# A change to a kernel

A Trainium2 kernel in Tile. Each change is traced through the code before it is run; then its result is given, and at the end why.

## The inputs

From the reference program:

~~~python
D_MODEL = 2048
BATCH = 1
SEQ = 256
DEPTH = 1
CHUNK = 64
N_META = 16
Q_BLOCK = 128
EPS = 1e-6
D_SSM = D_MODEL // 2
SSM_GROUP = 16
N_SSM_GROUPS = D_SSM // SSM_GROUP
SSM_STATE = 64
DT_MIN = 1e-3
DT_MAX = 1e-1
MLA_HEADS = 8
QK_NOPE = 128
QK_ROPE = 64
V_HEAD = 128
Q_LORA = 512
KV_LORA = 256
D_ATTN = MLA_HEADS * V_HEAD
ROPE_BASE = 10000.0
D_MIX = D_SSM + D_ATTN
D_IN = D_SSM + Q_LORA + KV_LORA + QK_ROPE
D_FF = 5504
CONV_W = 3
_first_inputs = first_inputs
_narrow_inputs = first_inputs
DEPTH_2 = 2
HEAD_DIM = 128
N_MIXERS = 4
HEADS_PER_MIXER = D_MODEL // HEAD_DIM // N_MIXERS
GROUP_WIDTH = HEADS_PER_MIXER * HEAD_DIM
MIX_WIDTH = N_MIXERS * GROUP_WIDTH
ROPE_THETA = 500000.0
ROPE_FRACTION = 4
NSA_KV_WIDTH = HEAD_DIM
NSA_CMP_BLOCK = 32
NSA_CMP_STRIDE = 16
NSA_CMP_HIDDEN = 256
NSA_SLC_BLOCK = 64
NSA_TOPK = 16
NSA_LOCAL_BLOCKS = 2
NSA_WINDOW = 512
DIFF_QK_DIM = HEAD_DIM // 2
D_FF_2 = 5632
CONV_WIDTH = 3
NEG_INF = -1e30
FORCE_SCORE = 1e9
def setup_inputs(seed=0):
    out = dict(first_inputs(seed))
    for name, value in second_inputs(seed + 1).items():
        if name != "x":
            out[name + "_2"] = value
    return out
def setup_inputs(seed=0):
    import zlib
    import numpy as np
    out = dict(_drawn_inputs(seed))
    spreads = {}
    factors = {'lam_re': 3.229,
     'norm_mix_pre_2': 8.0,
     'norm_mix_post_2': 8.0,
     'norm_mlp_pre_2': 8.0,
     'norm_mlp_post_2': 8.0,
     'nsa_pe_k_2': 8.0,
     'nsa_pe_v_2': 8.0,
     'nsa_cmp_k1_2': 8.0,
     'nsa_cmp_k2_2': 8.0,
     'nsa_cmp_v1_2': 8.0,
     'nsa_cmp_v2_2': 7.11,
     'fox_forget_bias_2': 8.0,
     'diff_lambda_2': 8.0,
     'diff_norm_2': 64.0,
     'mlp_conv_b_2': 28.234}
    for name, (base, spread) in spreads.items():
        noise = np.random.default_rng([zlib.crc32(name.encode()), seed]).standard_normal(out[name].shape)
        drawn = base * np.exp(spread * noise) if base else spread * noise
        out[name] = jnp.asarray(drawn.astype(out[name].dtype))
    for name, factor in factors.items():
        out[name] = (out[name] * factor).astype(out[name].dtype)
    return out
~~~

## The kernel

This version passes the check below. Parts that the changes do not touch are left out, as marked.

~~~python
import math
from collections import deque
from contextlib import ExitStack
import numpy as np
import concourse.bass as bass
import concourse.tile as tile
from concourse import mybir
import concourse._compat as _compat
def _quiet(msg, *args, **kwargs):
    kwargs.pop("level", None)
_compat.warn_once_per_call_stack = _quiet
_compat.log.warn_once_per_call_stack = _quiet
# ... lines 13 to 15 left out
OP = mybir.AluOpType
# ... lines 17 to 19 left out
NEG = -1e30
D = 2048
L = 272
LQ = 258
S = 256
CB = 16
NP1 = 43
NP2 = 44
# ... lines 28 to 64 left out
    return np.ascontiguousarray(np.stack(out), dtype=np.float32)
# ... lines 66 to 70 left out
A_SEQ = [0, 3, 1, 2]
# ... lines 72 to 102 left out
    return np.ascontiguousarray(np.stack(out), dtype=np.float32)
# ... lines 104 to 110 left out
def _consts1():
# ... lines 112 to 127 left out
    mm = np.full((128, 128), NEG, f)
# ... lines 129 to 131 left out
    return np.ascontiguousarray(np.concatenate([C, Sn, R.T, mA, mB, mm, iota], 1), dtype=f)
C1 = dict(cos=(0, 272), sin=(272, 544), R=(544, 672), mask=(672, 1088), mm=(1088, 1216), iota=(1216, 1488))
def _consts2():
# ... lines 135 to 137 left out
    parts = []
# ... lines 139 to 143 left out
    for t in range(2):
        nk = 128 * (t + 1)
        kk = nk - 1 - np.arange(nk)
# ... lines 147 to 178 left out
    at, off = {}, 0
    for n, a in parts:
        at[n] = (off, off + a.shape[1])
        off += a.shape[1]
    return np.ascontiguousarray(np.concatenate([a for _, a in parts], 1), dtype=f), at
_C2, C2 = _consts2()
def layout(i):
# ... lines 186 to 197 left out
    cw = np.concatenate([i["conv_w"][0], i["conv_b"]], 0)
# ... lines 199 to 214 left out
    for l in range(2):
        g2.append(np.concatenate([_cols(i[n][l]) for n in (
            "norm_mix_pre_2", "norm_mix_post_2", "norm_mlp_pre_2", "norm_mlp_post_2", "diff_norm_2")], 1))
# ... lines 218 to 222 left out
        cw = np.concatenate([i["mlp_conv_w_2"][l], i["mlp_conv_b_2"][l][None]], 0)
# ... lines 224 to 232 left out
class _Model:
    def __init__(self):
        self.wr, self.rd, self.alias = {}, {}, {}
    def keys(self, ap):
# ... lines 237 to 239 left out
        lo = ap.offset % pitch if pitch > 1 else ap.offset
        hi = lo
# ... lines 242 to 247 left out
    def run(self, clk, eng, outs, ins, cost, done=60.0):
# ... lines 249 to 268 left out
        self.model, self.pool, self.name, self.bufs, self.n = model, pool, name, bufs, {}
    def tile(self, shape, dt, name, bufs=None):
        t = self.pool.tile(shape, dt, name=name, **({} if bufs is None else dict(bufs=bufs)))
        c = self.n.get(name, 0)
        self.n[name] = c + 1
        self.model.alias[t.name] = (self.name, name, c % (bufs or self.bufs))
        return t
class _Engine:
    def __init__(self, k, eng, name):
        self.k, self.eng, self.name = k, eng, name
        self.clk = 0.0
        self.set = None
    def cost(self, name, out, ins, kw, a):
# ... lines 282 to 292 left out
        c += 93.0 * sum(not isinstance(kw.get(x, 0.0), (int, float)) for x in ("scale", "bias", "accum_out"))
# ... lines 294 to 298 left out
    def __getattr__(self, name):
        f = getattr(self.eng, name)
        def call(out, *a, **kw):
# ... lines 302 to 304 left out
            if name == "tensor_tensor_reduce":
                outs.append(ins.pop())
# ... lines 307 to 309 left out
class _Side:
    def __init__(self, gen):
        self.gen, self.ready, self.done = gen, 0.0, False
class Kern:
    NRAW = 5
    NQ = 8
    def __init__(self, ctx, tc, A, out, parts, taps):
        self.ctx, self.tc, self.nc, self.A, self.out, self.taps = ctx, tc, tc.nc, A, out, taps or {}
        nc = self.nc
        self.t = 0.0
        self.sides = []
        self.model = _Model()
        self.V = _Engine(self, nc.vector, "V")
        self.G = _Engine(self, nc.gpsimd, "G")
# ... lines 324 to 329 stand in the diff
        per = A["w2"].shape[0] // 2
        for l in range(2):
            if "l%d" % l in parts:
                for u in range(per):
                    units.append((A["w2"][l * per + u], 1088 if 8 <= u < 12 else 2048))
        self.units = units
        self.nl = self.ns = self.np = 0
        self.raws, self.ready = {}, deque()
        p = self.keep = self.pool("keep")
        self.X = p.tile([128, 16, L], F32, name="X")
        self.xp = self.pool("xp")
        self.xh, self.xl = [None] * 16, [None] * 16
        self.ident = p.tile([128, 128], F32, name="ident")
        self.ones = p.tile([128, 2], F32, name="ones")
        self.mhalf = p.tile([128, 4], F32, name="mhalf")
        self.wraw = self.pool("wraw", self.NRAW)
        self.wh = self.pool("wh", self.NQ)
        self.wl = self.pool("wl", self.NQ)
        self.work = self.pool("work", 2)
# ... lines 349 to 351 left out
        self.B = [self.P2[b // 2][:, b % 2] for b in range(8)]
    def pool(self, name, bufs=1, st=None, **kw):
        return _Pool(self.model, (st or self.ctx).enter_context(self.tc.tile_pool(name=name, bufs=bufs, reuse_waits="tile", **kw)), name, bufs)
    def slot(self, name, c, dt=F32R):
        pool = self.xp if name[0] == "x" else self.yp
        return pool.tile([128, L], dt, name="%s%d" % (name, c))
    def newx(self, c):
        self.xh[c], self.xl[c] = self.slot("xh", c), self.slot("xl", c)
        return self.xh[c], self.xl[c]
# ... lines 361 to 379 left out
    def side(self, gen):
        s = _Side(gen)
        self.sides.append(s)
        return s
    def run_until(self, cond):
        while not cond():
            self.pump()
            if not cond():
                self.t += 100
    def after(self, *engines, extra=150):
        return max([e.clk for e in engines]) + extra - self.t
    def mm(self, out, lhsT, rhs, start=True, stop=True, n=None, **kw):
        n = n or out.shape[-1]
        c = max(107.0, n / 2.4) * (4 if lhsT.dtype == F32 else 1)
        if "tile_position" in kw:
            c /= 4
        self.t = self.model.run(self.t, "P", [out], [lhsT, rhs], c)
        self.nc.tensor.matmul(out, lhsT, rhs, start=start, stop=stop, skip_group_check=True, **kw)
# ... lines 398 to 401 left out
    def load_ahead(self, upto):
        while self.nl < min(upto, 2 * len(self.units)):
# ... lines 404 to 406 left out
            r = self.wraw.tile([128, 1024], F32, name="wr")
            self.nc.sync.dma_start(r[:, :F], ap[:, j * F:(j + 1) * F])
            self.dclk = self.model.run(self.dclk, "D", [r[:, :F]], [], 1.43 * F, 1900.0)
            self.raws[self.nl] = (r, F)
            self.nl += 1
    def split(self):
        u, j = divmod(self.ns, 2)
        if u >= 2 * len(self.units):
            return False
        self.load_ahead(u + self.NRAW)
        r, F = self.raws[u]
        f = F // 2
        h = self.wh.tile([128, 512], F32R, name="wh")
        l = self.wl.tile([128, 512], F32R, name="wl")
        src = r[:, j * f:(j + 1) * f]
        self.H.activation(h[:, :f], src, AF.Copy)
        self.V.tensor_tensor(l[:, :f], src, h[:, :f].bitcast(F32), OP.subtract)
        self.ready.append((h, l))
        self.ns += 1
        if j == 1:
# ... lines 427 to 436 stand in the diff
        self.t = self.model.run(self.t, "P", [acc], [wh, wl, xh, xl], 3 * max(109.0, n / 2.4))
        nc.tensor.matmul(acc, wh, xh, start=start, stop=False, skip_group_check=True)
        nc.tensor.matmul(acc, wl, xh, start=False, stop=False, skip_group_check=True)
        nc.tensor.matmul(acc, wh, xl, start=False, stop=stop, skip_group_check=True)
    def acc4(self, b, n):
        if n > 256:
            return [self.B[b + a][:, :n] for a in range(4)]
# ... lines 444 to 449 stand in the diff
            h, l = self.next()
            xh, xl = xs(k)
            for a in range(4):
                c = slice(a * 128, a * 128 + 128)
                self.mm3(acc[a], h[:, c], l[:, c], xh, xl,
# ... lines 455 to 473 stand in the diff
            h, l = self.next()
            for t in range(2):
                ts = slice(t * 128, t * 128 + 128)
                self.mm3(acc[t], xh[k][:, ts], xl[k][:, ts], h[:, :f], l[:, :f], k == 0, k == 15)
            self.pump()
        return acc
    def split_act(self, hi, lo, src, gain):
        if gain is None:
            self.H.activation(hi, src, AF.Copy)
            self.V.tensor_tensor(lo, src, hi.bitcast(F32), OP.subtract)
        else:
            self.H.activation(hi, src, AF.Copy, scale=gain)
            self.V.scalar_tensor_tensor(lo, src, gain, hi.bitcast(F32), OP.mult, OP.subtract)
    def square(self, acc, src, first, eng=None):
        if first:
# ... lines 489 to 510 stand in the diff
    def now(self, gen):
        s = _Side(gen)
        while not s.done:
            self._step(s)
            if not s.done and not callable(s.ready):
                self.t = max(self.t, s.ready)
    def start(self):
        nc = self.nc
        nc.vector.memset(self.ones, 1.0)
        nc.vector.memset(self.mhalf, -0.5)
    def block1(self):
        nc, A = self.nc, self.A
        V, G, H = self.V, self.G, self.H
# ... lines 524 to 526 left out
        for c in range(4):
            (nc.sync if c % 2 == 0 else nc.scalar).dma_start(self.X[:, 4 * c:4 * c + 4], hT[:, 4 * c:4 * c + 4])
# ... lines 529 to 532 left out
        gn = dict(mix=g[:, 0:16], ffn=g[:, 16:32], fin=g[:, 32:48], qa=g[:, 48:52], kva=g[:, 52:54],
# ... lines 534 to 547 left out
        Xf = self.X.rearrange("p c n -> p (c n)")
        vv = Xf[:, 0:3072].rearrange("p (t n) -> p t n", t=3)
        qpe = Xf[:, 3072:3072 + 4 * LQ].rearrange("p (a n) -> p a n", a=4)
        kn, qn = [None] * 8, [None] * 8
        kpe = sp.tile([128, L], F32, name="kpe")
        rB = sp.tile([128, L], F32, name="rB1")
        acc0 = self.work.tile([128, L], F32, name="acc")
        def chunk(c):
            xc = self.X[:, c]
            self.split_act(*self.newx(c), xc, gn["mix"][:, c:c + 1])
            self.square(acc0, xc, c == 0)
        state = dict(u=0, s5=0, c=0)
        def pre(i):
            while state["c"] < min(16, 2 * i + 4):
                chunk(state["c"])
                state["c"] += 1
        xs272 = lambda k, a: (self.xh[k], self.xl[k])
        xs258 = lambda k, a: (self.xh[k][:, 14:L], self.xl[k][:, 14:L])
        tg = [0]
        def banks():
            tg[0] ^= 1
            return [self.B[2 * tg[0]], self.B[2 * tg[0] + 1]]
        s5 = self.side(self.s5(sp, sp2, s5p, cc, u, ysm, gn, state))
        two = lambda ap: ap.rearrange("p (j r) -> p r j", r=2)
# ... lines 572 to 578 stand in the diff
        for t in range(0, 8, 2):
            acc = [b[:, :L] for b in banks()]
            self.pair(acc, 16, xs272, pre if t == 0 else None)
            if t == 0:
                ev["first"] = self.side(first_evac(acc))
            else:
                if t == 2:
                    self.run_until(lambda: ev["first"].done)
                for a in range(2):
                    V.tensor_tensor(two_(u[t + a]), two(acc[a]), two(rB), OP.mult)
                state["u"] = t + 2
        accq = self.work.tile([128, L], F32, name="acc")
        qa_ = [(self.slot("yh", 8 + c), self.slot("yl", 8 + c)) for c in range(4)]
        qah = lambda c: (qa_[c][0][:, :LQ], qa_[c][1][:, :LQ])
        for t in range(0, 4, 2):
            acc = [b[:, :LQ] for b in banks()]
            self.pair(acc, 16, xs258)
            for a in range(2):
                raw = self.work.tile([128, L], F32, name="ra")[:, :LQ]
                V.tensor_tensor(raw, acc[a], rB[:, 14:L], OP.mult)
                self.square(accq[:, :LQ], raw, t + a == 0)
                self.split_act(*qah(t + a), raw, gn["qa"][:, t + a:t + a + 1])
# ... lines 601 to 607 stand in the diff
        acc = [b[:, :L] for b in banks()]
        self.pair(acc, 16, xs272)
        for a in range(2):
            raw = self.work.tile([128, L], F32, name="ra")
# ... lines 612 to 618 stand in the diff
            for kk in range(4):
                k = 4 * i + kk
                c = slice(kk * 128, kk * 128 + 128)
                self.mm3(acc, h[:, c], l[:, c], self.xh[k], self.xl[k], k == 0, k == 15)
            self.pump()
        V.tensor_tensor(kpe, acc, rB, OP.mult)
        def rope(dst, n, c0):
            yield self.after(V)
            bank = self.B[7][:, :n]
            self.mm(bank, cc["R"], dst)
            a = self.work.tile([128, L], F32, name="ra")[:, :n]
            V.tensor_tensor(a, bank, cc["sin"][:, c0:c0 + n], OP.mult)
            G.tensor_tensor(dst, dst, cc["cos"][:, c0:c0 + n], OP.mult)
            V.tensor_tensor(dst, dst, a, OP.add)
        ropes = [self.side(rope(kpe, L, 0))]
        xq = lambda k, a: qah(k)
        for t in range(0, 12, 2):
            acc = [b[:, :LQ] for b in banks()]
            self.pair(acc, 4, xq)
            if t == 0:
                self.run_until(lambda: sq_.done)
            for a in range(2):
                if t < 8:
                    qn[t + a] = self.slot("xl", 8 + t + a, F32)
                dst = qn[t + a][:, :LQ] if t < 8 else qpe[:, t - 8 + a]
                V.tensor_tensor(dst, acc[a], rqB[:, :LQ], OP.mult)
                if t >= 8:
                    ropes.append(self.side(rope(dst, LQ, 14)))
        xk = lambda k, a: kvh(k)
        for t in range(0, 8, 2):
            acc = [b[:, :L] for b in banks()]
            self.pair(acc, 2, xk)
            if t == 0:
                self.run_until(lambda: sk_.done)
            for a in range(2):
                kn[t + a] = self.slot("xh", 8 + t + a, F32)
                V.tensor_tensor(kn[t + a], acc[a], rkB, OP.mult)
        wid = (128, 128, 16)
        for hf in range(2):
            accs = [self.B[b] for b in ((0, 1, 2) if hf == 0 else (3, 0, 1))]
            for k in range(2):
                h, l = self.next()
                kh, kl = kvh(k)
                for t in range(3):
                    ts = slice(128 * t, 128 * t + wid[t])
                    self.mm3(accs[t][:wid[t], :], kh[:, ts], kl[:, ts], h, l, k == 0, k == 1)
                self.pump()
            for t in range(3):
                w = wid[t]
                H.activation(vv[:w, t, hf * 512:hf * 512 + 512], accs[t][:w, :], AF.Copy, scale=rkt[:w, t:t + 1])
        self.run_until(lambda: all(r.done for r in ropes))
# ... lines 670 to 676 stand in the diff
        xo = lambda base: (lambda k, a: (yh[base + k][:, :LQ], yl[base + k][:, :LQ]))
        for t in range(0, 16, 2):
            acc = [b[:, :LQ] for b in banks()]
            self.pair(acc, 8, xo(8))
            if t == 0:
                self.run_until(lambda: sb_.done)
            for a in range(2):
                tmp = self.work.tile([128, L], F32, name="ra")[:, :LQ]
                xc = self.X[:, t + a, 14:L]
                V.tensor_tensor(tmp, acc[a], rbB[:, :LQ], OP.mult)
                G.tensor_tensor(xc, xc, tmp, OP.add)
        self.run_until(lambda: s5.done)
        acca = self.work.tile([128, L], F32, name="acc")[:, :LQ]
        def gsplit(c):
            a, b = self.newx(c)
            H.activation(ysm[c], ysm[c], AF.Gelu_apprx_tanh)
            self.split_act(a[:, :LQ], b[:, :LQ], ysm[c][:, 14:L], None)
        state["c"] = 0
        def gpre(i):
            while state["c"] < min(8, i + 3):
                gsplit(state["c"])
                state["c"] += 1
        for gq in range(2):
            acc = self.s4(4 * gq, range(8), lambda k: (self.xh[k][:, :LQ], self.xl[k][:, :LQ]), LQ, gpre if gq == 0 else None)
            for a in range(4):
                j = 4 * gq + a
                sg = self.work.tile([128, L], F32, name="ra")[:, :LQ]
                H.activation(sg, acc[a], AF.Sigmoid, bias=gn["bglu"][:, j:j + 1])
                ya = self.work.tile([128, L], F32, name="ra")[:, :LQ]
                V.tensor_tensor(ya, sg, ysm[j][:, 14:L], OP.mult)
                yh[j] = self.slot("yl", 4) if j == 0 else self.slot("yh", j - 1)
                yl[j] = self.slot("yh", 7) if j == 0 else self.slot("yl", j - 1 if j < 5 else j)
# ... lines 709 to 715 stand in the diff
            self.pair(acc, 8, xo(0))
            if t == 0:
                self.run_until(lambda: sa_.done)
            for a in range(2):
                c = t + a
                tmp = self.work.tile([128, L], F32, name="ra")[:, :LQ]
                xc = self.X[:, c, 14:L]
                V.tensor_tensor(tmp, acc[a], raB[:, :LQ], OP.mult)
                V.tensor_tensor(xc, xc, tmp, OP.add)
                self.square(accf, xc, c == 0)
                a_, b_ = self.newx(c)
                self.split_act(a_[:, :LQ], b_[:, :LQ], xc, gn["ffn"][:, c:c + 1])
        mx.close()
        ff = ExitStack()
        fp = self.pool("f1", 1, ff)
        fp2 = self.pool("f1b", 2, ff)
        hh = fp.tile([128, NP1, S], F32, name="hh")
# ... lines 733 to 739 stand in the diff
            acc = [b[0][:, :LQ], b[1][:, :S]]
            self.pair(acc, 16, xf)
            if j == 0:
                self.run_until(lambda: sf_.done)
            gt = fp2.tile([128, LQ], F32, name="gt")
            V.tensor_tensor(gt, acc[0], rfB[:, :LQ], OP.mult)
            vt = fp2.tile([128, S], F32, name="vt")
            V.tensor_tensor(vt, acc[1], rfB[:, 2:LQ], OP.mult)
            cv = self.conv(fp2, gt, cw[:, j], "cv")
# ... lines 749 to 763 stand in the diff
        ff.close()
        return upd
    def conv(self, pool, u, w, name):
        V = self.V
        n = u.shape[-1] - 2
        cv = pool.tile([128, S], F32, name=name)
        V.tensor_scalar(cv, u[:, 2:2 + n], w[:, 2:3], w[:, 3:4], OP.mult, OP.add)
        V.scalar_tensor_tensor(cv, u[:, 1:1 + n], w[:, 1:2], cv, OP.mult, OP.add)
        V.scalar_tensor_tensor(cv, u[:, 0:n], w[:, 0:1], cv, OP.mult, OP.add)
        return cv
    def hsplit(self, pool, hh, k):
        a = pool.tile([128, S], F32R, name="hhh", bufs=5)
# ... lines 776 to 783 stand in the diff
            xh, xl = q.popleft()
            for j in range(4):
                h, l = self.next()
                for a in range(4):
                    c = slice(a * 128, a * 128 + 128)
                    self.mm3(acc[4 * j + a], h[:, c], l[:, c], xh, xl, k == 0 and a % 2 == 0, False)
                self.pump()
        self.dacc, self.dq = acc, q
# ... lines 792 to 807 stand in the diff
        J = L // 2
        prm = sp.tile([128, 16, 32], F32, name="s5prm")
        P = [prm[:, a] for a in range(16)]
        lre, lim, ldt = s5p[:, 0:32], s5p[:, 32:64], s5p[:, 64:96]
        dt, r, th, n, sn, cs, t0, t1, fre, fim, fr, r2, gre, gim, lr, li = P
        e = self.small.tile([128, 2], F32, name="e")
        V.memset(e, math.e)
        eb = e[:, 0:1].to_broadcast([128, 32])
        G.tensor_tensor(dt, eb, ldt, OP.pow)
        V.tensor_tensor(t0, lre, dt, OP.mult)
        V.tensor_tensor(th, lim, dt, OP.mult)
        G.tensor_tensor(r, eb, t0, OP.pow)
# ... lines 820 to 822 left out
        V.tensor_scalar(n, n, M, None, OP.subtract)
# ... lines 824 to 831 left out
        H.activation(t0, fr, AF.Sin, scale=0.5 * sc)
        H.activation(sn, fr, AF.Sin, scale=sc)
# ... lines 834 to 861 left out
        def weights():
            b4 = lambda ap: ap.rearrange("p (j c) -> p j c", j=4)
            for ct in range(8):
# ... lines 865 to 890 left out
                bank = self.B[7]
# ... lines 892 to 921 left out
        ps = self.P2[2]
# ... lines 923 to 940 left out
        for s in range(16):
# ... lines 942 to 983 left out
            if b == 1:
                yield self.after(G)
                BT, C, m = wts[ct]
                bank = self.B[6]
                self.mm(bank[:, 0:J], m, u[ct][:, 0:J], True, False)
                for o, wi, n_ in ((0, 2, J - 1), (J, 0, J)):
                    for ri in range(2):
                        for j in range(4):
                            rows = slice(32 * j, 32 * j + 32)
                            src = h4[j % 2][ri][:, J * (j // 2):J * (j // 2) + n_]
# ... lines 994 to 1001 left out
    def mla(self, sp, cc, qn, qpe, kn, kpe, vv, yh, yl, accb, gain):
        V, G, H, nc = self.V, self.G, self.H, self.nc
        scale = 1.0 / math.sqrt(192.0)
# ... lines 1005 to 1026 left out
        bank = self.B[0]
        self.mm(bank[:16, 0:128], qm, k8, True, False)
        self.mm(bank[:16, 0:128], zq, km, False, True)
        V.tensor_tensor_reduce(z, bank[:16, 0:128], cc["mm"][:16], -scale, BIG, OP.add, OP.min, s[:, 0:1])
        H.activation(z, z, AF.Exp, bias=s[:, 0:1], scale=-1.0, accum_out=s[:, 1:2])
# ... lines 1032 to 1036 left out
        def head(h, ln):
# ... lines 1038 to 1054 left out
            yield self.after(V)
# ... lines 1056 to 1061 left out
            H.activation(pt0[:, 2:258], b[:, 0:256], AF.Copy)
            V.tensor_copy(pt1[:, 128:256], b[:, 256:384])
            V.tensor_copy(pt1[:16, 0:128], a[:16, 0:128])
            H.activation(pt2[:16], a[:16, 128:256], AF.Copy)
            yield self.after(V, H)
            hs = slice(128 * h, 128 * h + 128)
            O = a[:, 0:LQ]
            self.mm(O, vv[:, 0, hs], pt0, True, False)
            self.mm(O[:, 2:258], vv[:, 1, hs], pt1, False, False)
            self.mm(O[:, 130:258], vv[:16, 2, hs], pt2[:16], False, True)
            yh[8 + h], yl[8 + h] = self.slot("yh", 8 + h), self.slot("yl", 8 + h)
            self.split_act(yh[8 + h][:, :LQ], yl[8 + h][:, :LQ], O, gain[:, h:h + 1])
            self.square(accb, O, h == 0)
            yield 300
        def lanes(i):
            for h in range(i, 8, 2):
                yield from head(h, lane[i])
        ss = [self.side(lanes(0)), self.side(lanes(1))]
        self.run_until(lambda: all(s.done for s in ss))
    def layer(self, l, upd, last):
        nc, A = self.nc, self.A
        V, G, H = self.V, self.G, self.H
        g = self.g2[l]
# ... lines 1085 to 1110 stand in the diff
        yl = yp.tile([128, 12, S], F32R, name="yl2")
        def ys(k, a=0):
            if 8 <= k < 12:
                return self.xl[k - 8][:, :S], self.xl[k - 4][:, :S]
            k = k if k < 8 else k - 4
            return yh[:, k], yl[:, k]
        c2t = yp.tile([128, A["c2"].shape[1]], F32, name="c2t")
# ... lines 1118 to 1121 left out
        G.memset(self.tb, 0.0)
        G.memset(self.pc, 0.0)
        at = ExitStack()
        sp = self.pool("a1_", 1, at)
        sp2 = self.pool("a2_", 2, at)
        lp = self.pool("a4_", 4, at)
        self.lp, self.sp, self.sp2 = lp, sp, sp2
        a2 = sp.tile([128, 836], F32, name="a2t")
        nc.gpsimd.dma_start(a2, A["a2"][l])
# ... lines 1131 to 1137 stand in the diff
        sides = {}
        q = sp2.tile([128, 4, S], F32, name="q")
        qr = sp2.tile([128, 4, S], F32, name="k")
# ... lines 1141 to 1147 stand in the diff
        f_ = self.side(first(accs))
        accs = self.s4(bk(), range(16), xs, S)
        self.run_until(lambda: f_.done)
        for a in range(4):
            V.tensor_tensor(aux[:, a], accs[a], rB, OP.mult)
        sides["cmp"] = self.side(self.compress(E, aux))
        sides["rk"] = self.side(self.rope(aux[:, 2:4], aux[:, 2:4], 2, "A"))
        vsw = sp2.tile([128, 2, 512], F32, name="v")
        accs = self.m2(bk(), self.xh, self.xl, 272)
        for t in range(2):
            H.activation(vsw[:, t, :272], accs[t], AF.Copy, scale=rt[:, t:t + 1])
        self.gates(E, vsw)
        sides["A"] = [self.side(s) for s in self.mix_a(E, q, qr, aux, vsw, sides)]
        def proj(scale):
# ... lines 1162 to 1164 left out
            for dst, sc in ((q, scale), (k, None)):
                accs = self.s4(bk(), range(16), xs, S)
                for a in range(4):
                    if sc is None:
                        V.tensor_tensor(dst[:, a], accs[a], rB, OP.mult)
                    else:
                        V.scalar_tensor_tensor(dst[:, a], accs[a], sc, rB, OP.mult, OP.mult)
                yield dst
            accs = self.m2(bk(), self.xh, self.xl, 512)
            H.activation(v[:, 0], accs[0], AF.Copy, scale=rt[:, 0:1])
            V.tensor_scalar(v[:, 1], accs[1], rt[:, 1:2], None, OP.mult)
            yield v
        it = proj(None)
        dq = next(it)
        rq = self.side(self.rope(dq, dq, 4, "D"))
        dk = next(it)
        rk = self.side(self.rope(dk, dk, 4, "D"))
        dv = next(it)
        ok = lambda: rq.done and rk.done
        sides["D"] = [self.side(s) for s in self.mix_d(E, dq, dk, dv, ok)]
        self.run_until(lambda: all(s.done for s in sides["A"]))
        it = proj(128.0 ** -0.5)
        bq, bkk, bv = next(it), next(it), next(it)
        sides["B"] = [self.side(s) for s in self.mix_b(E, bq, bkk, bv)]
        self.run_until(lambda: all(s.done for s in sides["D"]))
        it = proj(128.0 ** -0.5)
        cq, ck, cv = next(it), next(it), next(it)
        sides["C"] = [self.side(s) for s in self.mix_c(E, cq, ck, cv)]
        b0, b1 = 0, 2
        for i, m in enumerate(A_SEQ):
            self.run_until(lambda: all(s.done for s in sides["ADBC"[i]]))
            for b in (b0, b1):
                a01 = self.s4(b, range(4 * m, 4 * m + 4), ys, S, None, i == 0, i == 3)
        for c in range(16):
# ... lines 1199 to 1234 stand in the diff
        ff = ExitStack()
        fp = self.pool("f2", 1, ff)
        fp2 = self.pool("f2b", 2, ff)
        hh = fp.tile([128, NP2, S], F32, name="hh2")
        cw = fp.tile([128, 2 * NP2, 4], F32, name="cw2")
        nc.gpsimd.dma_start(cw, A["cw2"][l].rearrange("p (a b) -> p a b", b=4))
        rfB = fp.tile([128, S], F32, name="rfB2")
# ... lines 1242 to 1280 stand in the diff
        V, G = self.V, self.G
        c2 = self.c2
        bc = lambda ap: ap[:, None, :].to_broadcast([128, 2, S])
        yield self.after(V)
        for i in range(0, n, 2):
            b = yield from self.take(1)
            ps = self.B[b[0]]
            self.mm(ps, c2("R" + kind), src[:, i:i + 2])
            t = self.sp.tile([128, 2, S], F32, name="rt")
            V.tensor_tensor(t, ps.rearrange("p (a n) -> p a n", a=2), bc(c2("sin" + kind)), OP.mult)
            G.tensor_tensor(dst[:, i:i + 2], src[:, i:i + 2], bc(c2("cos" + kind)), OP.mult)
# ... lines 1292 to 1295 left out
    def take(self, n):
        while len(self.free) < n:
# ... lines 1298 to 1300 left out
    def gates(self, E, vsw):
        V, H = self.V, self.H
        sp = self.sp
        gt = sp.tile([128, 2, 12], F32, name="gt2")
        H.activation(gt, vsw[:, :, 256:268], AF.Exp, scale=-1.0)
# ... lines 1306 to 1312 left out
        H.activation(a, a, AF.Exp, scale=-1.0)
        H.activation(a, a, AF.Ln, bias=1.0)
        V.scalar_tensor_tensor(x, x, 0.0, a, OP.min, OP.subtract)
        E["logf"] = x
    def compress(self, E, aux):
        V, G, H, nc = self.V, self.G, self.H, self.nc
# ... lines 1319 to 1321 left out
        for w in range(2):
            pe = a2[:, 260 + 32 * w:292 + 32 * w]
            src = aux[:, w]
# ... lines 1325 to 1353 left out
        ps = self.B[b[0]]
# ... lines 1355 to 1369 left out
    def probs(self, bank, q, k, z, sm, scale, mul=None, bias=None):
        V, H = self.V, self.H
# ... lines 1372 to 1388 left out
        V = self.V
        V.tensor_scalar(z[:, 0:128], z[:, 0:128], sm[:, 4:5], None, OP.mult)
        V.tensor_scalar(z[:, 128:384], z[:, 128:384], sm[:, 5:6], None, OP.mult)
    def turn(self, bank, z, pt, mask=None):
# ... lines 1393 to 1401 left out
    def mix_a(self, E, q, qr, aux, vsw, sides):
        V, G, H = self.V, self.G, self.H
        sp, c2 = self.sp, self.c2
        scale = 128.0 ** -0.5
        gates = E["gates"]
        done = {}
# ... lines 1408 to 1462 left out
    def mix_c(self, E, q, k, v):
        V, H = self.V, self.H
        ready = {}
# ... lines 1466 to 1499 left out
        V, H = self.V, self.H
# ... lines 1501 to 1528 left out
    def mix_d(self, E, q, k, v, ok):
        V, G, H = self.V, self.G, self.H
        sp = self.sp
        scale = 64.0 ** -0.5
# ... lines 1533 to 1586 left out
    def block2(self, parts, upd):
        nc, A = self.nc, self.A
        self.g2 = []
        for l in range(2):
            self.g2.append(self.keep.tile([128, 65], F32, name="g2_%d" % l))
            nc.gpsimd.dma_start(self.g2[l], A["g2"][l])
        for l in range(2):
            if "l%d" % l in parts:
                upd = self.layer(l, upd, l == 1 or "l1" not in parts)
# ... lines 1596 to 1600 left out
def build(tc, A, out, parts=("b1", "l0", "l1"), taps=None, x_in=None):
    nc = tc.nc
    with ExitStack() as ctx:
# ... lines 1604 to 1606 left out
        if "b1" in parts:
            upd = k.block1()
        else:
            nc.gpsimd.dma_start(k.ident, A["ident"])
            nc.gpsimd.dma_start(k.X[:, :, CB:L], x_in.rearrange("p (c n) -> p c n", c=16))
            upd = None
# ... lines 1613 to 1627 left out
~~~

## The check

Each version is built for the chip and then run in the instruction-level simulator with its race detector on. The run must end, and the outputs must be finite and agree with the reference within bounds. A version can fail by a data race, a semaphore race, a deadlock, NaN or inf, wrong values, a read of memory that it has not written, or a refusal by the build. The simulator fills memory that was never written with NaN and refuses most reads of bytes that still belong to an earlier tile. Tile gives a tile its slot at its first write; tiles of one tag take their slots in the order in which the code first writes them, while other ready work may be reordered; a deadlock over slots is found when the kernel is built.

## Change 1, to the kernel above

~~~diff
--- before.py
+++ after.py
@@ -324,6 +324,8 @@
         self.H = _Engine(self, nc.scalar, "H")
         self.dclk = 0.0
         self.free = [4, 5, 6, 7]
+        self.order = [2, 3, 0, 1]
+        self.lead = self.NQ - 1
         units = []
         if "b1" in parts:
             units += [(A["w1"][u], 2048) for u in range(A["w1"].shape[0])]
@@ -427,10 +429,29 @@
             del self.raws[u]
         return True
     def next(self):
-        while self.ns < self.np + self.NQ - 1 and self.split():
-            pass
+        n = 0
+        while self.ns < self.np + self.lead and self.split():
+            n += 1
+            if n == 2 and self.ns > self.np:
+                break
         self.np += 1
         return self.ready.popleft()
+    def fill(self, n):
+        while n and self.ns < self.np + self.NQ and self.split():
+            n -= 1
+    def staged(self, n, *stages):
+        for i in range(n + len(stages) - 1):
+            for s in reversed(range(len(stages))):
+                if 0 <= i - s < n:
+                    stages[s](i - s)
+            yield i
+    def lead_in(self, gen, ahead):
+        n = [0]
+        def pre(i):
+            self.lead = max(2, self.NQ - 1 - i)
+            while n[0] < i + ahead and next(gen, None) is not None:
+                n[0] += 1
+        return pre
     def mm3(self, acc, wh, wl, xh, xl, start, stop):
         nc = self.nc
         n = acc.shape[-1]
@@ -444,6 +465,8 @@
         return [self.B[b + a // 2][:, (a % 2) * 256:(a % 2) * 256 + n] for a in range(4)]
     def s4(self, b, ks, xs, n, pre=None, start=True, stop=True):
         acc = self.acc4(b, n)
+        if not pre:
+            self.lead = self.NQ - 1
         for i, k in enumerate(ks):
             if pre:
                 pre(i)
@@ -455,19 +478,28 @@
                          start and i == 0 and (n > 256 or a % 2 == 0), stop and i == len(ks) - 1)
             self.pump()
         return acc
-    def pair(self, accs, nk, xs, pre=None, same_bank=False):
-        for i in range(nk // 2):
+    def pair(self, accs, nk, xs, pre=None, same_bank=False, tail=0, evac=None):
+        def part(w, i, a):
+            h, l = w
+            for kk in range(2):
+                k = 2 * i + kk
+                o = kk * 256 + a * 128
+                xh, xl = xs(k, a)
+                self.mm3(accs[a], h[:, o:o + 128], l[:, o:o + 128], xh, xl,
+                         k == 0 and not (same_bank and a), k == nk - 1)
+        for i in range(nk // 2 - tail):
             if pre:
                 pre(i)
-            h, l = self.next()
-            for kk in range(2):
-                k = 2 * i + kk
-                for a in range(2):
-                    o = kk * 256 + a * 128
-                    xh, xl = xs(k, a)
-                    self.mm3(accs[a], h[:, o:o + 128], l[:, o:o + 128], xh, xl,
-                             k == 0 and not (same_bank and a), k == nk - 1)
+            w = self.next()
+            for a in range(2):
+                part(w, i, a)
             self.pump()
+        if tail:
+            ws = [self.next() for _ in range(tail)]
+            for a in range(2):
+                for i in range(tail):
+                    part(ws[i], nk // 2 - tail + i, a)
+                evac(a)
     def m2(self, b, xh, xl, f, pre=None):
         acc = [self.B[b + t][:, :f] for t in range(2)]
         for k in range(16):
@@ -489,22 +521,41 @@
             self.H.activation(acc, src, AF.Square)
         else:
             n = acc.shape[-1]
-            sq = self.work.tile([128, L], F32, name="sq")
+            sq = self.work.tile([128, L], F32, name="sq", bufs=3)
             self.H.activation(sq[:, :n], src, AF.Square)
             (eng or self.G).tensor_tensor(acc, acc, sq[:, :n], OP.add)
-    def stats(self, acc, n, nfeat, bank, rB, r_tok=None):
+    def sumsq(self, count, n, eng):
+        acc = self.work.tile([128, L], F32, name="acc")[:, :n]
+        parts, t = [acc], {}
+        def sq(c, src):
+            t[c] = acc if c == 0 else self.work.tile([128, L], F32, name="sq", bufs=3)[:, :n]
+            self.H.activation(t[c], src, AF.Square)
+        def add(c):
+            if c == count - 1:
+                parts.append(t[c])
+            elif c > 0:
+                eng.tensor_tensor(acc, acc, t[c], OP.add)
+        return parts, sq, add
+    def turnaround(self, gen):
+        next(gen)
+        self.fill(4)
+        self.now(gen)
+    def stats(self, accs, n, nfeat, bank, rB, r_tok=None, wait=()):
+        if wait:
+            yield self.after(*wait)
         nt = -(-n // 128)
         r = r_tok if r_tok is not None else self.small.tile([128, 4], F32, name="rtok")
         ms = self.small.tile([128, 4], F32, name="ms")
         w = [min(128, n - 128 * t) for t in range(nt)]
         for t in range(nt):
-            self.mm(bank[:w[t], t:t + 1], acc[:, 128 * t:128 * t + w[t]], self.ones[:, 0:1])
+            for i, acc in enumerate(accs):
+                self.mm(bank[:w[t], t:t + 1], acc[:, 128 * t:128 * t + w[t]], self.ones[:, 0:1], i == 0, i == len(accs) - 1)
         full = sum(x == 128 for x in w)
         spans = [(128, 0, full)] + ([(w[-1], full, full + 1)] if full < nt else [])
         for p, a, b in spans:
             self.V.tensor_scalar(ms[:p, a:b], bank[:p, a:b], 1.0 / nfeat, EPS, OP.mult, OP.add)
             self.G.tensor_tensor(r[:p, a:b], ms[:p, a:b], self.mhalf[:p, a:b], OP.pow)
-        yield 1900
+        yield self.after(self.G)
         for t in range(nt):
             self.tr(bank[:, 64 + 128 * t:64 + 128 * t + w[t]], r[:w[t], t:t + 1].to_broadcast([w[t], 128]))
         self.H.activation(rB[:, :n], bank[:, 64:64 + n], AF.Copy)
@@ -572,7 +623,7 @@
         two_ = lambda ap: ap.rearrange("p (r j) -> p r j", r=2)
         ev = {}
         def first_evac(acc):
-            yield from self.stats(acc0, L, D, self.B[7], rB)
+            yield from self.stats([acc0], L, D, self.B[7], rB, wait=(V, G))
             for a in range(2):
                 V.tensor_tensor(two_(u[a]), two(acc[a]), two(rB), OP.mult)
             state["u"] = 2
@@ -601,7 +652,7 @@
         rqB = sp.tile([128, L], F32, name="rqB")
         rkB = sp.tile([128, L], F32, name="rkB")
         rkt = sp.tile([128, 4], F32, name="rkt")
-        sq_ = self.side(self.stats(accq[:, :LQ], LQ, 512, self.B[7], rqB))
+        sq_ = self.side(self.stats([accq[:, :LQ]], LQ, 512, self.B[7], rqB, wait=(V, G)))
         acck = self.work.tile([128, L], F32, name="acc")
         kv_ = [(self.slot("yh", 12 + c), self.slot("yl", 12 + c)) for c in range(2)]
         kvh = lambda c: kv_[c]
@@ -612,7 +663,7 @@
             V.tensor_tensor(raw, acc[a], rB, OP.mult)
             self.square(acck, raw, a == 0)
             self.split_act(*kvh(a), raw, gn["kva"][:, a:a + 1])
-        sk_ = self.side(self.stats(acck, L, 256, self.B[7], rkB, rkt))
+        sk_ = self.side(self.stats([acck], L, 256, self.B[7], rkB, rkt, wait=(V, G)))
         acc = banks()[0][:, :L]
         for i in range(4):
             h, l = self.next()
@@ -670,7 +721,7 @@
         accb = self.work.tile([128, L], F32, name="acc")[:, :LQ]
         self.mla(sp, cc, qn, qpe, kn, kpe, vv, yh, yl, accb, gn["oattn"])
         rbB = sp.tile([128, L], F32, name="rbB")
-        sb_ = self.side(self.stats(accb, LQ, 1024, self.B[3], rbB))
+        sb_ = self.side(self.stats([accb], LQ, 1024, self.B[3], rbB, wait=(V, G)))
         for c in range(4):
             nc.gpsimd.dma_start(self.X[:, 4 * c:4 * c + 4], hT[:, 4 * c:4 * c + 4])
         tg[0] = 1
@@ -709,7 +760,7 @@
                 self.square(acca, ya, j == 0, V)
                 self.split_act(yh[j][:, :LQ], yl[j][:, :LQ], ya, gn["ossm"][:, j:j + 1])
         raB = sp.tile([128, L], F32, name="rqB")
-        sa_ = self.side(self.stats(acca, LQ, 1024, self.B[7], raB))
+        sa_ = self.side(self.stats([acca], LQ, 1024, self.B[7], raB, wait=(V, G)))
         accf = self.work.tile([128, L], F32, name="acc")[:, :LQ]
         for t in range(0, 16, 2):
             acc = [b[:, :LQ] for b in banks()]
@@ -733,7 +784,7 @@
         cw = fp.tile([128, NP1, 4], F32, name="cw1")
         nc.gpsimd.dma_start(cw, A["cw1"].rearrange("p (a b) -> p a b", b=4))
         rfB = fp.tile([128, L], F32, name="rfB")
-        sf_ = self.side(self.stats(accf, LQ, D, self.B[7], rfB))
+        sf_ = self.side(self.stats([accf], LQ, D, self.B[7], rfB, wait=(V, G)))
         xf = lambda k, a: (self.xh[k][:, 2 * a:LQ], self.xl[k][:, 2 * a:LQ])
         for j in range(NP1):
             b = banks()
@@ -749,15 +800,16 @@
             sg = fp2.tile([128, S], F32, name="sg")
             H.activation(sg, cv, AF.Silu)
             G.tensor_tensor(hh[:, j], sg, vt, OP.mult)
-        self.down(fp2, hh, NP1)
-        accx = self.work.tile([128, L], F32, name="acc")[:, :S]
-        rxB = self.work.tile([128, L], F32, name="rP")
+        self.down(fp2, hh, NP1, tg[0])
+        rxB = self.work.tile([128, L], F32, name="rP", bufs=1)
+        parts, sq, add = self.sumsq(16, S, G)
         def ev1(c, ps):
             xc = self.X[:, c, CB:L]
             V.tensor_tensor(xc, xc, ps, OP.add)
-            self.square(accx, xc, c == 0, V)
+            sq(c, xc)
+            add(c)
         self.down_tail(fp2, hh, NP1, ev1)
-        self.now(self.stats(accx, S, D, self.B[0], rxB))
+        self.turnaround(self.stats(parts, S, D, self.B[4], rxB))
         def upd(c):
             xc = self.X[:, c, CB:L]
             V.scalar_tensor_tensor(xc, xc, gn["fin"][:, c:c + 1], rxB[:, :S], OP.mult, OP.mult)
@@ -776,8 +828,9 @@
         b = pool.tile([128, S], F32R, name="hhl", bufs=5)
         self.split_act(a, b, hh[:, k], None)
         return a, b
-    def down(self, pool, hh, n):
-        acc = [self.B[a // 2][:, (a % 2) * 256:(a % 2) * 256 + S] for a in range(16)]
+    def down(self, pool, hh, n, last):
+        self.order = [2, 3, 1 - last, last]
+        acc = [a for g in self.order for a in self.acc4(2 * g, S)]
         q = deque([self.hsplit(pool, hh, 0)])
         for k in range(n - 4):
             q.append(self.hsplit(pool, hh, k + 1))
@@ -792,16 +845,14 @@
     def down_tail(self, pool, hh, n, evac):
         acc = self.dacc
         xs = [self.dq.popleft()]
-        pend = None
+        while len(xs) < 4:
+            xs.append(self.hsplit(pool, hh, n - 4 + len(xs)))
         for j in range(4):
-            for i in range(4):
-                if len(xs) < 4:
-                    xs.append(self.hsplit(pool, hh, n - 4 + len(xs)))
-                h, l = self.next()
-                for a in range(4):
-                    c = slice(a * 128, a * 128 + 128)
+            ws = [self.next() for _ in range(4)]
+            for a in range(4):
+                c = slice(a * 128, a * 128 + 128)
+                for i, (h, l) in enumerate(ws):
                     self.mm3(acc[4 * j + a], h[:, c], l[:, c], *xs[i], False, i == 3)
-            for a in range(4):
                 evac(4 * j + a, acc[4 * j + a])
     def s5(self, sp, sp2, s5p, cc, u, ys, gn, state):
         V, G, H, nc = self.V, self.G, self.H, self.nc
@@ -1085,26 +1136,21 @@
         g_mix, g_mixp, g_mlp, g_mlpp, dn = g[:, 0:16], g[:, 16:32], g[:, 32:48], g[:, 48:64], g[:, 64:65]
         st = ExitStack()
         S_ = S
-        acc = self.work.tile([128, L], F32, name="acc")[:, :S]
-        prog = dict(c=0)
-        def prep(gain, accx):
-            def f(c):
-                if upd_[0]:
-                    upd_[0](c)
+        def prep(upd, gain):
+            parts, sq, add = self.sumsq(16, S, G)
+            def up(c):
+                if upd:
+                    upd(c)
+            def hi(c):
                 xc = self.X[:, c, CB:L]
-                a, b = self.newx(c)
-                self.split_act(a[:, :S], b[:, :S], xc, gain[:, c:c + 1])
-                self.square(accx, xc, c == 0)
-            return f
-        def pre_of(f):
-            prog["c"] = 0
-            def pre(i):
-                while prog["c"] < min(16, i + 3):
-                    f(prog["c"])
-                    prog["c"] += 1
-            return pre
-        upd_ = [upd]
-        pre = pre_of(prep(g_mix, acc))
+                a, _ = self.newx(c)
+                H.activation(a[:, :S], xc, AF.Copy, scale=gain[:, c:c + 1])
+                sq(c, xc)
+            def lo(c):
+                V.scalar_tensor_tensor(self.xl[c][:, :S], self.X[:, c, CB:L], gain[:, c:c + 1], self.xh[c][:, :S].bitcast(F32), OP.mult, OP.subtract)
+                add(c)
+            return parts, self.lead_in(self.staged(16, up, hi, lo), 5)
+        acc, pre = prep(upd, g_mix)
         xs = lambda k: (self.xh[k][:, :S], self.xl[k][:, :S])
         yp = self.pool("y2", 1, st)
         yh = yp.tile([128, 12, S], F32R, name="yh2")
@@ -1131,7 +1177,7 @@
         rB = sp.tile([128, S], F32, name="rB2")
         rt = sp.tile([128, 4], F32, name="rt2")
         E = dict(l=l, a2=a2, ys=ys, dn=dn)
-        tg = [1]
+        tg = [self.order[3]]
         def bk():
             tg[0] ^= 1
             return 2 * tg[0]
@@ -1141,7 +1187,7 @@
         aux = sp.tile([128, 4, S], F32, name="aux")
         accs = self.s4(bk(), range(16), xs, S, pre)
         def first(accs):
-            yield from self.stats(acc, S, D, self.B[7], rB, rt)
+            yield from self.stats(acc, S, D, self.B[7], rB, rt, wait=(V, G))
             for a in range(4):
                 V.tensor_tensor(q[:, a], accs[a], rB, OP.mult)
             yield from self.rope(qr, q, 4, "A")
@@ -1199,36 +1245,48 @@
             self.tap("y%d_%d" % (l, c), ys(c)[0].bitcast(F32))
         at.close()
         mixed = [None] * 16
-        accm = self.work.tile([128, L], F32, name="acc")[:, :S]
+        parts, sq, add = self.sumsq(16, S, G)
         def evm(c, ps):
             mixed[c] = self.slot("xh", c, F32)[:, :S]
-            H.activation(mixed[c], ps, AF.Copy)
-            self.square(accm, ps, c == 0, V)
-        for gi in range(2):
-            for a, ps in enumerate(self.acc4(2 * gi, S)):
-                evm(4 * gi + a, ps)
+            if c < 15:
+                H.activation(mixed[c], ps, AF.Copy)
+            sq(c, ps)
+            if c == 15:
+                H.activation(mixed[c], ps, AF.Copy)
+        def evms():
+            for c in range(8):
+                evm(c, (self.acc4(0, S) + self.acc4(2, S))[c])
+                yield 900
+                add(c)
+        ev = self.side(evms())
         accs = []
         for m in A_SEQ:
-            accs = self.s4(0, range(4 * m, 4 * m + 4), ys, S, None, m == A_SEQ[0], m == A_SEQ[-1])
-        for a in range(4):
-            evm(8 + a, accs[a])
+            accs = self.s4(4, range(4 * m, 4 * m + 4), ys, S, None, m == A_SEQ[0], m == A_SEQ[-1])
+        self.run_until(lambda: ev.done)
         for p in range(2):
-            ab = [self.B[2 + p][:, 256 * a:256 * a + 256] for a in range(2)]
-            self.pair(ab, 16, ys, None, True)
-            for a in range(2):
+            ab = [self.B[6 + p][:, 256 * a:256 * a + 256] for a in range(2)]
+            def evp(a):
                 evm(12 + 2 * p + a, ab[a])
-        rmB = self.work.tile([128, L], F32, name="rP")[:, :S]
-        self.now(self.stats(accm, S, D, self.B[0], rmB))
+                add(12 + 2 * p + a)
+            if p == 0:
+                def eva():
+                    for a in range(4):
+                        evm(8 + a, accs[a])
+                        yield 900
+                        add(8 + a)
+                ev = self.side(eva())
+            self.pair(ab, 16, ys, None, True, 4, evp)
+            if p == 0:
+                self.run_until(lambda: ev.done)
+        rmB = self.work.tile([128, L], F32, name="rP", bufs=1)[:, :S]
+        self.turnaround(self.stats(parts, S, D, self.B[0], rmB))
         def upd2(c):
             xc = self.X[:, c, CB:L]
             t = self.work.tile([128, L], F32, name="ra")[:, :S]
             V.scalar_tensor_tensor(t, mixed[c], g_mixp[:, c:c + 1], rmB, OP.mult, OP.mult)
-            V.tensor_tensor(xc, xc, t, OP.add)
-        upd_[0] = upd2
+            (V if c < 4 or c % 2 == 0 else G).tensor_tensor(xc, xc, t, OP.add)
         st.close()
-        accf = self.work.tile([128, L], F32, name="acc")[:, :S]
-        fpre = prep(g_mlp, accf)
-        pre = pre_of(fpre)
+        accf, pre = prep(upd2, g_mlp)
         tg[0] = 1
         first_accs = self.s4(bk(), range(16), xs, S, pre)
         self.tap("xm%d" % l, self.X[:, :, CB:L])
@@ -1242,39 +1300,54 @@
         pads = [fp.tile([128, LQ], F32, name="pad%d" % i) for i in range(4)]
         for pd in pads:
             G.memset(pd[:, 0:2], 0.0)
-        sf = self.side(self.stats(accf, S, D, self.B[7], rfB))
+        sf = self.side(self.stats(accf, S, D, self.B[7], rfB, wait=(V, G)))
         npad = [0]
         def evac(t, accs):
+            yield 0
+            pd = []
+            for a in range(4):
+                pd.append(pads[npad[0] % 4])
+                npad[0] += 1
+                V.tensor_tensor(pd[a][:, 2:LQ], accs[a], rfB, OP.mult)
+                if a % 2:
+                    yield 0
             for i in range(2):
                 j = t + i
                 cvs = []
                 for a in range(2):
-                    pd = pads[npad[0] % 4]
-                    npad[0] += 1
-                    V.tensor_tensor(pd[:, 2:LQ], accs[2 * i + a], rfB, OP.mult)
-                    cvs.append(self.conv(fp2, pd, cw[:, j + NP2 * a], "cv%d" % a))
+                    cvs.append(self.conv(fp2, pd[2 * i + a], cw[:, j + NP2 * a], "cv%d" % a))
+                    yield 0
                 H.activation(cvs[0], cvs[0], AF.Gelu_apprx_tanh)
                 G.tensor_tensor(hh[:, j], cvs[0], cvs[1], OP.mult)
+                yield 0
+        evs = deque()
         for t in range(0, NP2, 2):
+            if len(evs) > 1:
+                e = evs.popleft()
+                self.run_until(lambda: e.done)
             accs = first_accs if t == 0 else self.s4(bk(), range(16), xs, S)
             if t == 0:
                 self.run_until(lambda: sf.done)
-            evac(t, accs)
-        self.down(fp2, hh, NP2)
+            evs.append(self.side(evac(t, accs)))
+        self.down(fp2, hh, NP2, tg[0])
         yo = [None] * 16
-        accy = self.work.tile([128, L], F32, name="acc")[:, :S]
-        ryB = self.work.tile([128, L], F32, name="rP")[:, :S]
+        ryB = self.work.tile([128, L], F32, name="rP", bufs=1)[:, :S]
+        parts, sq, add = self.sumsq(16, S, G)
         def evy(c, ps):
             yo[c] = self.slot("xh", c, F32)[:, :S]
-            H.activation(yo[c], ps, AF.Copy)
-            self.square(accy, ps, c == 0, V)
+            if c < 15:
+                H.activation(yo[c], ps, AF.Copy)
+            sq(c, ps)
+            add(c)
+            if c == 15:
+                H.activation(yo[c], ps, AF.Copy)
         self.down_tail(fp2, hh, NP2, evy)
-        self.now(self.stats(accy, S, D, self.B[0], ryB))
+        self.turnaround(self.stats(parts, S, D, self.B[4], ryB))
         def upd3(c):
             xc = self.X[:, c, CB:L]
             t = self.work.tile([128, L], F32, name="ra")[:, :S]
             V.scalar_tensor_tensor(t, yo[c], g_mlpp[:, c:c + 1], ryB, OP.mult, OP.mult)
-            (V if c % 2 == 0 or not last else G).tensor_tensor(xc, xc, t, OP.add)
+            (V if c < 4 or c % 2 == 0 else G).tensor_tensor(xc, xc, t, OP.add)
         ff.close()
         return upd3
     def rope(self, dst, src, n, kind):
~~~

### Trace

1. Hunks, in order.
 - `order`, `lead`: new scheduling state.
 - `next`: at most two splits a call while something is queued. `fill`, `staged`, `lead_in`: new. Tags `wh`/`wl`, 8 slots each.
 - `s4`: resets `lead` when there is no `pre`.
 - `pair`: loop turned to a-outer, with an optional tail that takes several weights first.
 - `square`, `sumsq`: tag `sq` with 3 slots; `rP` gets 1.
 - `stats`: list of accumulators, optional wait, `after(self.G)` in place of 1900.
 - `down`, `down_tail`: bank order by `self.order`; four weights taken per group.
 - `layer`: staged `prep`; `evms`, `eva`, `evp` on banks 0-3, 4-5, 6-7; FFN evacuation becomes sides; `turnaround`.

2. `next` and `lead`. Can `ready.popleft()` meet an empty queue? `lead` is at least 2, so with ns = np the loop splits. The break needs `self.ns > self.np`, so one entry exists. `fill` stops at ns = np + 8, so its newest tile np+7 takes the slot of np-1, already consumed. A following `next` sees ns ≥ np+7, splits nothing and pops. Closed by those conditions.

3. `lead_in` and `staged`. At trip i the stages run `lo(i-2)`, `hi(i-1)`, `up(i)`.
 - `pre(0)` makes five trips (0..4), so `lo` has reached chunk 2 before k=0.
 - `pre(7)` brings twelve trips, `lo` to 9.
 - `pre(13)` brings 18 trips, and trip 17 runs `lo(15)` and `add(15)`. `pre(14)` gets None and stops.
 Trip 0 yields 0, which `is not None` accepts. Every xh and xl chunk is written before its matmul. `lead` is left at 2, and the next `s4` without `pre` sets it to 7.

4. Does `hi(c)` overwrite `mixed[c]` or `yo[c]` (same tag `xh%d`) before `upd2(c)` reads it? `up(c)` is traced in trip c and `hi(c)` in trip c+1, so the read precedes and the slot waits for it. The old xl tiles used by `ys(8..11)` are read by matmuls traced before the second `prep`.

5. `sumsq`. Chunk 0 squares straight into `acc`; 1..14 go through `sq` and a G add, both in SBUF, which GpSimd may read. Chunk 15 is left as a second part. `parts` gains it in `add(15)`, before each `stats` is created. `prep` holds at most two live squares in three slots, and no new `sq` comes before `stats` reads part 15. The matmuls go start, then accumulate, per column. The start for column 1 clears bits over the bank and quadrants but not data, as the Trainium skill's PSUM page says, and column 0 is complete. Space: sq gains 1088 bytes, rP loses 1088.

6. `pair` with `same_bank`. For p=0 both accumulators lie in bank 6. At i=0, a=0 starts and clears the bits; a=1 then has start False and overwrites clear columns. No later start falls in that bank, so the tail sums survive. `evp(0)` reads one half before the a=1 tail matmuls write the other; the tile dependency orders the same-bank accesses.

7. The tail calls `next` four times before any of those matmuls. With ns = np0+6 at entry the calls bring ns to np0+7, +8, +9, +10. Tiles np0+8 and np0+9 therefore need the slots of np0 and np0+1, whose readers come later in the code. Is that a cycle? The blocked splits wait for tail matmuls of np0. Those need ws[0..3], already split, and for a=1 `evp(0)`, which needs `xh12`, a `sq` slot and earlier adds. None of these needs tile np0+8. Other tags and ready work may go past the blocked split, so no cycle shows. `down_tail` is the same: four weights held, a=3 matmuls last, evacuations independent of the prefetched weights. Its four live hsplits fit five slots.

8. FFN evacuation sides. `evac(t)` reads its banks in its second and third step and ends at the tenth. `s4(t+2)` makes 16 pumps and writes the other bank pair; `s4(t+4)`, on the same pair, is preceded by `run_until` on t's side. The pads are shared by all trips: could `evac(t+2)` write pad 0 before `evac(t)` has traced its conv? `evac(t)` has 16 pumps for ten steps with zero delay, so it is finished first provided a pump steps a ready side once. The body of `pump` is left out.

9. The end: after t=42 nothing waits, and `down` starts. Its order is banks 4-7, then 1-last, then last. The side for 42 reads group last. In `down` at k=0, pumps follow j=0, j=1 and j=2 before j=3 starts in group last. Step one yields 0, step two reads accumulators 0 and 1, step three reads 2 and 3. Three pumps give exactly three steps. Group 1-last belongs to 40, read during t=42's 16 pumps. hh[42] and hh[43] are needed only in `down_tail`, after 160 pumps. It closes with no spare pump, on the same assumption about `pump`.

10. `evms`/`eva`. Banks 0-3 are read by `evms` while `s4(4, ...)` fills 4-5; `run_until(ev.done)` precedes the pairs on 6 and 7. `eva` reads 4-5 and is awaited after p=0. `evp(0)` may add chunk 12 before `eva` adds 10; a sum does not mind, and the square of 10 has its add traced before the square of 11. The later rebinding of `sq` and `add` comes after `evm` is last called.

11. `stats` with a wait on B[7] or B[3]. Each step writes the bank and reads it before its yield, so `rope` on B[7] between steps does no harm. B[3] is awaited (`sb_.done`) before t=2 takes banks 2 and 3. The `acc` tag alternates two tiles, and each `stats` is awaited before a third is written. `turnaround` uses B[4] or B[0] after all reads there are traced. `tg = [self.order[3]]` makes the first `s4` use 1-last, already evacuated.

12. Forecast: no fault is certain. The riskiest new access is the read of group last by the final `evac`, closed by the three pumps ahead of j=3. After it comes the weight prefetch in the tails, closed because no held matmul depends on the blocked tile. If something fails, a slot deadlock or wrong values there would come first. A pass is expected.

Verdict before the run: it passes the check (chance of passing: 72 in 100).

### Result

The version deadlocked.

~~~text
DeadlockException: Deadlock detected!
Tile wh_14151 (needed by I-14153, InstActivation from kernel.py::308) is waiting for a slot of tag 'wh' (without tag= or offset=, a tile's tag is its name) of pool 'wh' (bufs=8); all of that tag's slots are held by wh_14021, wh_14037, wh_14059, wh_14075, wh_14093, wh_14109, wh_14141, wh_14145.
Tile wr_14221 (needed by I-14222, InstDMACopy from kernel.py::410) is waiting for a slot of tag 'wr' (without tag= or offset=, a tile's tag is its name) of pool 'wraw' (bufs=5); all of that tag's slots are held by wr_14019, wr_14057, wr_14091, wr_14139, wr_14149.
If the tiles on a line above must be live at the same time, raise bufs= for their tag or give some of them another tag.
  line 1696, in kernel: with _tile.TileContext(nc) as tc:
~~~

## Trying a fix

The message has wh_14151 waiting while eight wh tiles, wh_14021 to wh_14145, are held. Counting ids places it in block1's down_tail at j = 0: 14 ids after the last down matmuls (rxB, acc, three hsplits) come wr_14139 and wh_14141. If wh_14021 is weight np0, wh_14141 and wh_14145 are np0+6 and np0+7, and wh_14151 is np0+8, split by the third of four next calls. It needs np0's slot, whose readers run through the a = 3 matmuls, traced later between the evac calls. The line ws = [self.next() for _ in range(4)] set this off. Step 7 counted it but relied on reordering past the split. wr_14221 waits in turn for wr_14019, which wh_14151 reads. A repair can bound a batch's splits at np0+8. The pair tail has the same slip.

~~~diff
--- before.py
+++ after.py
@@ -437,4 +437,11 @@
         self.np += 1
         return self.ready.popleft()
+    def batch(self, n):
+        lead, top, ws = self.lead, self.np + self.NQ, []
+        for _ in range(n):
+            self.lead = min(lead, top - self.np)
+            ws.append(self.next())
+        self.lead = lead
+        return ws
     def fill(self, n):
         while n and self.ns < self.np + self.NQ and self.split():
@@ -496,5 +503,5 @@
             self.pump()
         if tail:
-            ws = [self.next() for _ in range(tail)]
+            ws = self.batch(tail)
             for a in range(2):
                 for i in range(tail):
@@ -849,5 +856,5 @@
             xs.append(self.hsplit(pool, hh, n - 4 + len(xs)))
         for j in range(4):
-            ws = [self.next() for _ in range(4)]
+            ws = self.batch(4)
             for a in range(4):
                 c = slice(a * 128, a * 128 + 128)
~~~

Batch lets ns reach at most np0+8, so no split asks for the slot of a weight whose readers are still to be traced. The next group starts with four queued weights and splits two and two, into slots already read in code order. The queue cannot run empty, and no space is added. The remaining risk is a second fault later, in the evacuation sides or in left-out code, because the build stopped in block1. Chance of passing: 77 in 100.

The patched version passed the check.

The run confirms that bounding the batch ends the deadlock and that no second fault hid behind it; the patched version was not run on a chip. The patch cures the fault and keeps the weight-first tails. It gives up only prefetch beyond eight tiles inside a batch. No run tested the `pair` hunk alone. The 14 ids alone would fit `layer` too; the 62 that `ev1` and the sixteen `mm3` fill before the next `wr` decide for `block1`.

## Why change 1 failed

A tile's slot is free at its last coded read, not at its pop. `next` splits while `self.ns < self.np + self.lead`, and `np` moves at the pop. Before the change, in `pair` and `down_tail`, each popped weight was read by its four `mm3` before the following `next()`, so with the bound `self.NQ - 1` a split never asked for the slot of a weight whose reads were still to be coded.

The data alone shows no cycle; the engines likely close it. Accumulators a=0 and a=1 share a bank, so the a=1 matmuls wait for the vector read in `evac(0)`. That read is coded behind the vector subtraction of the blocked split, which waits for its activation. The run shows that bounding the splits is enough, not which engine failed to pass. The rule on slots comes from the message and the code.

On a chip. The build stops while the instructions are being ordered, so no program exists and nothing reaches a chip.

The trace in hindsight. Step 7 found the place and the right count, then closed it with "Other tags and ready work may go past the blocked split, so no cycle shows" and, for `down_tail`, "evacuations independent of the prefetched weights". Independence of data was taken for freedom to run. The vector reads in `ev1`, which `down_tail` calls as `evac`, share an engine with the blocked split's subtraction and are coded later. Passing it was assumed, not shown.

Step 2's "already consumed" is true of `fill`, which only `turnaround` calls, after the matmuls of the popped tiles are coded. It did not ask the same of `next`, where with `lead` 7 it holds only if a tile's matmuls are coded before the second `next()` after its pop. Step 7 did see the inversion, in "whose readers come later in the code", and still let it pass. Step 12's forecast repeated that slip in "closed because no held matmul depends on the blocked tile". The patched version needs no such argument: in both tails, a split asks only for slots whose reads are already coded.

To carry over. When a change takes several prefetched tiles before reading any, count slots from the last coded read, not from the pop. If a ninth first write of an eight-slot tag is coded before that read, and the path to the read needs later work on an engine that the blocked split also uses and that must issue in the order written, as under `tc.manual_schedule()`, treat it as a slot deadlock.
